# A change to a kernel

A Trainium2 kernel in raw Bass. Each change is traced through the code before it is run; then its result is given, and at the end why.

## The inputs

From the reference program:

~~~python
D_MODEL = 1024
BATCH = 1
SEQ = 512
DEPTH = 1
HEAD_DIM = 64
N_HEADS = 8
N_KV_HEADS = 2
GROUP = N_HEADS // N_KV_HEADS
WINDOW = 128
BLOCK = 128
ATTN_SCALE = HEAD_DIM ** -0.5
ATTN_WIDTH = N_HEADS * HEAD_DIM
KV_WIDTH = N_KV_HEADS * HEAD_DIM
CONV_GROUPS = 8
CONV_WIDTH = CONV_GROUPS * 64
CONV_K = 3
IN_WIDTH = ATTN_WIDTH + 2 * KV_WIDTH + 3 * CONV_WIDTH + 2 * D_MODEL
D_FF = 2816
FFN_CONV_K = 3
NORM_EPS = 1e-5
DEPTH_2 = 2
CHUNK = 64
MIX_WIDTH = D_MODEL
ATT_HEADS = 8
ATT_HEAD_DIM = 64
ATT_WIDTH = ATT_HEADS * ATT_HEAD_DIM
LEFT_CHUNKS = 8
BAND = (LEFT_CHUNKS + 1) * CHUNK
REL_CLIP = 256
RET_HEADS = 4
RET_HEAD_DIM = 128
RET_WIDTH = RET_HEADS * RET_HEAD_DIM
SPLIT_WIDTHS = (ATT_WIDTH, ATT_WIDTH, ATT_WIDTH, ATT_WIDTH,
                RET_WIDTH, RET_WIDTH, RET_WIDTH, RET_WIDTH)
IN_WIDTH_2 = sum(SPLIT_WIDTHS)
EPS = 1e-6
ROPE_BASE = 10000.0
NEG_INF = -1e30
_drawn_inputs = setup_inputs
def setup_inputs(seed=0):
    out = dict(first_inputs(seed))
    for name, value in second_inputs(seed + 1).items():
        if name != "x":
            out[name + "_2"] = value
    return out
def setup_inputs(seed=0):
    import zlib
    import numpy as np
    out = dict(_drawn_inputs(seed))
    spreads = {}
    factors = {'sinks': 7.599, 'ffn_norm': 2.922, 'rel_bias_2': 8.0, 'final_gain_2': 2.867}
    for name, (base, spread) in spreads.items():
        noise = np.random.default_rng([zlib.crc32(name.encode()), seed]).standard_normal(out[name].shape)
        drawn = base * np.exp(spread * noise) if base else spread * noise
        out[name] = __import__('jax').numpy.asarray(drawn.astype(out[name].dtype))
    for name, factor in factors.items():
        out[name] = (out[name] * factor).astype(out[name].dtype)
    return out
~~~

## The kernel

This version passes the check below. Parts that the changes do not touch are left out, as marked.

~~~python
from contextlib import ExitStack
import numpy as np
import concourse.bass as bass
from concourse import mybir
F32 = mybir.dt.float32
F32R = mybir.dt.float32r
I32 = mybir.dt.int32
ALU = mybir.AluOpType
ACT = mybir.ActivationFunctionType
P = 128
SEQ = 512
NB = SEQ // P
D = 1024
KT = D // P
D_FF = 2816
# ... lines 16 to 20 left out
RET_HEADS, RET_DIM = 4, 128
FF_PASSES = FT // 2
IN1, BRANCH, OUT1, UP, DOWN = 0, 34, 42, 50, 94
IN2, OUT2, LAYER_UNITS = 116, 148, 40
UNITS = IN2 + 2 * LAYER_UNITS
LAYERS = 2
# ... lines 27 to 31 left out
ROTATED_TILES = ("q0", "q1", "k0", "k1", "q2", "q3", "k2", "k3")
DOWN_ORDER = [0, 2, 1, 3, 4, 6, 5, 7]
# ... lines 34 to 43 stand in the diff
FIRST_UNITS = 4
def main_bank(u):
    if FIRST_UNITS <= u < FIRST_UNITS + 3:
        return u
    if ATT1 <= u < ATT1 + len(ROUNDS1) + 3:
        return (u - ATT1) % 3
    layer_unit = (u - IN2) % LAYER_UNITS
    if u >= IN2 and THREE_FIRST <= layer_unit < THREE_FIRST + THREE_UNITS:
# ... lines 52 to 58 left out
def shape_constants():
# ... lines 60 to 62 left out
    for h in range(RET_HEADS):
# ... lines 64 to 68 left out
        keys = np.exp((MIDDLE - P * np.arange(STATES)[None, :] - p) * log_g) * RET_DIM ** -0.5
# ... lines 70 to 74 left out
def two_pi_parts(scale):
    rest, parts = 2 * np.pi * scale, []
    for _ in range(5):
        unit = 2.0 ** (np.floor(np.log2(rest)) - 8)
# ... lines 79 to 86 left out
):
# ... lines 88 to 91 left out
    K = 1024
    placed = [base]
# ... lines 94 to 98 left out
    ident = keep("ident", [P, P], F32)
# ... lines 100 to 102 left out
    placed[0] = (placed[0] + 2 * K - 1) // (2 * K) * (2 * K)
# ... lines 104 to 106 left out
    h = keep("h", [P, KT, SEQ], F32)
    x_hi = keep("x_hi", [P, KT, SEQ], F32R)
# ... lines 109 to 119 stand in the diff
    gg = keep("gg", [P, KT], F32)
    sink_cols = keep("sink_cols", [P, 8], F32)
    consts = keep("consts", [P, N_CONSTS], F32)
    peak = keep("peak", [P, 2, 2, 2], F32)
    neg_peak = keep("neg_peak", [P, 2, 2, 2], F32)
    total = keep("total", [P, 2, 2, 2], F32)
    sink_exp = keep("sink_exp", [P, 2, 2, 2], F32)
    share = keep("share", [P, 2, 2, 2], F32)
# ... lines 128 to 131 left out
    def at(name, shape, dt, kb):
        size = int(np.prod(shape[1:])) * 4
        end = region + int(kb * K) + size
        assert end <= 229344, (name, end - 229344)
        return nc.alloc_sbuf_tensor_at(name, shape, dt, offset=region + int(kb * K))
# ... lines 137 to 151 left out
    q1 = at("q1", [P, 4, SEQ], F32, 64)
    k_twice = at("k_twice", [P, 2, SEQ], F32, 72)
# ... lines 154 to 162 stand in the diff
    g_hi = at("g_hi", [P, FT, SEQ], F32R, 0)
    g_lo = at("g_lo", [P, FT, SEQ], F32R, 44)
    up_in = at("up_in", [P, 2, SEQ + 2], F32, 88)
    gate_y = at("gate_y", [P, 2, SEQ], F32, 92.0625)
    val_y = squares
# ... lines 168 to 172 left out
    rv = at("rv", [P, NB, SEQ], F32, 44)
    rel = at("rel", [P, 8, SEQ], F32, 52)
# ... lines 175 to 183 stand in the diff
    decayed = at("decayed", [P, 2, SEQ], F32, 88)
    y_hi = at("y_hi", [P, KT, SEQ], F32R, 8)
# ... lines 186 to 188 left out
    turns_i = nc.alloc_sbuf_tensor_at("turns_i", [P, SEQ], I32, offset=squares_at)
    turns_f = nc.alloc_sbuf_tensor_at("turns_f", [P, SEQ], F32, offset=squares_at + 4 * SEQ)
    out_rows = at("out_rows", [P, NB, D], F32, 28)
    gain_row = at("gain_row", [P, D], F32, 76)
    main = [nc.alloc_psum_tensor(f"main{i}", [P, SEQ], F32) for i in range(4)]
# ... lines 194 to 212 stand in the diff
        return straight_pair[:, n % 2, :]
    def swapped(n):
        return swapped_pair[:, n % 2, :]
    def round_banks(n):
        return (aux[2], main[3]) if n % 2 else (aux[0], aux[1])
    def spans(steps, blocks):
        at, placed = 0, []
        for t, b in steps:
            width = P * len(blocks(b))
# ... lines 222 to 224 left out
    rounds1 = [spans(steps, lambda b: list(range(max(b - 1, 0), b + 1))) for steps in ROUNDS1]
    rounds2 = [spans(steps, lambda b: list(range(b + 1))) for steps in ROUNDS2]
# ... lines 227 to 231 left out
    def block_of(tile, b):
        return tile[:, b * P:(b + 1) * P]
# ... lines 234 to 237 left out
    def sem(name):
        return nc.alloc_semaphore(name)
# ... lines 240 to 282 left out
    peaked = sem("peaked")
# ... lines 284 to 291 stand in the diff
    attn_ready = sem("attn_ready")
# ... lines 293 to 341 left out
    class Steps:
# ... lines 343 to 345 left out
        def then(self, instruction):
            self.n += 1
            instruction.then_inc(self.semaphore, 1)
        def settle(self):
            self.engine.wait_ge(self.semaphore, self.counts.get(self.n, self.n))
# ... lines 351 to 363 left out
    ROWS = IN2 + LAYER_UNITS * (LAYERS - 1) + 32
# ... lines 365 to 370 stand in the diff
        if in_rows(u):
# ... lines 372 to 376 left out
    block_cm = nc.Block()
# ... lines 378 to 384 stand in the diff
        def load(slot, first, second):
            sp.dma_start(raw[:, slot, 0:4, :], first).then_inc(raw_loaded[slot], 16)
            sp.dma_start(raw[:, slot, 4:8, :], second).then_inc(raw_loaded[slot], 16)
        def projection(n, w, c0):
            panel(n, tile_rows(w, 0, 4, c0, 256), tile_rows(w, 4, 4, c0, 256))
        def x_chunk(c):
            sp.dma_start(x_rows[:, :, 256 * c:256 * c + 256],
                         x[0, :, 256 * c:256 * c + 256].rearrange("(b p) d -> p b d", p=P))\
                .then_inc(x_loaded[c], 16)
        def small_loads():
            rows = lambda v: v.rearrange("(t p) -> t p", p=P)
            sp.dma_start(vec_rows[C_BIN:C_FFN, :], rows(b_in[0])).then_inc(vec_loaded, 16)
            sp.dma_start(vec_rows[C_FFN:C_FIN, :], rows(ffn_norm[0])).then_inc(vec_loaded, 16)
            sp.dma_start(vec_rows[C_FIN:C_GAIN, :], rows(final_norm)).then_inc(vec_loaded, 16)
            sp.dma_start(vec_rows[C_GAIN:C_FGAIN, :],
                          norm_gain_2.rearrange("l (t p) -> (l t) p", p=P)).then_inc(vec_loaded, 16)
            sp.dma_start(vec_rows[C_FGAIN:C_CONV, :], rows(final_gain_2)).then_inc(vec_loaded, 16)
# ... lines 402 to 405 left out
            sp.dma_start(sink_cols[:], sinks.to_broadcast((P, 8))).then_inc(vec_loaded, 16)
            sp.dma_start(bias_rows[:], rel_bias_2.rearrange("l h r -> (l h) r")).then_inc(bias_loaded, 16)
# ... lines 408 to 422 left out
        for i in range(2, 17):
            projection(i, w_in[0], IN1_TILES[2 * i] * P)
            if i == 6:
                sp.wait_ge(band_ready, 1)
                sp.dma_start(band_rows, band[:]).then_inc(band_stored, 16)
# ... lines 428 to 432 left out
        with sp.Fori(0, FF_PASSES) as i:
            counts = snapped(sp, [4 * i + UP - 2, 4 * i + UP])
            columns = snapped(sp, [256 * i, 256 * i + D_FF])
            for part in range(2):
                halves = [w_up[0][512 * j:512 * j + 512, bass.ds(columns[part], 256)]
                          .rearrange("(k p) c -> p k c", p=P) for j in range(2)]
                sp.wait_ge(lo_ready, counts[part])
                load((UP // 2 + part) % 2, *halves)
        for i in range(11):
# ... lines 442 to 447 left out
            sp.wait_ge(lo_ready, 2 * n - 2)
            for j in range(2):
                dst = raw[:, n % 2, 4 * j:4 * j + 4, :].rearrange("p (k c) n -> p k (c n)", c=2)
# ... lines 451 to 456 stand in the diff
                             tile_rows(w, 2 * (pair + e), 2, column, 512)).then_inc(raw_loaded[n % 2], 16)
        for layer in range(LAYERS):
            n0 = (IN2 + LAYER_UNITS * layer) // 2
# ... lines 460 to 468 left out
        sp.wait_ge(rotated, 8 * LAYERS)
        sp.dma_start(gain_row[:], final_gain_2.rearrange("(a d) -> a d", a=1).to_broadcast((P, D)))\
            .then_inc(gain_loaded, 16)
        for b in range(NB):
            rows = slice(b * P, (b + 1) * P)
            sp.wait_ge(right_ready, b + 1)
            sp.dma_start(out[0, rows, 512:], out_rows[:, b, 512:]).then_inc(out_stored, 16)
            sp.wait_ge(left_ready, b + 1)
            sp.dma_start(out[0, rows, 0:512], out_rows[:, b, 0:512]).then_inc(out_stored, 16)
        sp.wait_ge(out_stored, 32 * NB)
    @block.tensor
    def _(pe):
        def products(u, bank, rows, right_hi, right_lo, first, last, waits=None):
# ... lines 482 to 522 left out
        def spread_factor(index):
            pe.wait_ge(diagonal_ready, index + 1)
            if index == 3:
                pe.wait_ge(factor_ready, 3)
            spread_diagonal().then_inc(factor_spread, 1)
        def turn_v():
            for b in range(NB):
# ... lines 530 to 557 stand in the diff
                key = keys(t)[:, blocks[0] * P:(blocks[-1] + 1) * P]
# ... lines 559 to 577 stand in the diff
                pe.transpose(main[3][:, 0:P], ident[:], ident[:])
        warm_up(3)
        pe.wait_ge(mix_loaded, 16)
        pe.transpose(aux[3][:, 0:KT], vec_rows[0:KT, :], ident[0:KT, 0:KT]).then_inc(vec_turned, 1)
# ... lines 582 to 612 left out
        for a in range(2):
            done = pe.transpose(aux[0][:, 128 + 66 * a:194 + 66 * a], tap_rows[:, a, :],
                                ident[0:66, 0:66])
# ... lines 616 to 618 left out
        def slot1(r):
            if r == 0:
# ... lines 621 to 635 stand in the diff
                turn_v()
        for u in range(BRANCH, OUT1):
            operands_wait(u)
            if u == BRANCH:
                pe.wait_ge(attn_ready, 4)
                pe.wait_ge(conv_ready, 4)
                pe.wait_ge(mixed_read, len(ROUNDS1))
# ... lines 643 to 683 left out
        for layer in range(LAYERS):
            u0 = IN2 + LAYER_UNITS * layer
            def slot2(r, layer=layer, u0=u0):
                if r == 0 and layer == LAYERS - 1:
                    pe.wait_ge(h_copied, KT)
                for t in range(4):
                    if t in [step[0] for m in rounds_scored(r, ROUNDS2) for step in ROUNDS2[m]]:
# ... lines 691 to 697 stand in the diff
                    pe.wait_ge(ret_decayed, n)
                for b in range(NB):
                    done = pe.matmul(block_of(aux[0], b), block_of(rk[:, head, :], b),
                                     block_of(rq[:, head, :], b), start=True, stop=True)
# ... lines 702 to 820 left out
        for v in range(6):
            pe.wait_ge(lo_ready, ROWS + v + 1)
            for k in (2 * (v % 4), 2 * (v % 4) + 1):
                if v < 4:
                    pe.wait_ge(y_ready, KT * (LAYERS - 1) + k + 1)
# ... lines 826 to 838 left out
    def _(act):
        steps = Steps(act, scalar_step)
# ... lines 841 to 846 left out
        def split(u, loaded=None, done=None):
# ... lines 848 to 853 left out
            act.activation(w_hi[:, u % 4, :, :], raw_unit(u), ACT.Copy).then_inc(hi_ready, 1)
        def input_tile(n, k, gain):
            act.activation(x_hi[:, k, :], h[:, k, :], ACT.Copy, scale=gain).then_inc(x_hi_ready, 1)
            square(n, k)
        def square(n, k, two=False):
# ... lines 859 to 861 left out
            if two:
                if n > 2 * KT + 1:
                    act.wait_ge(final_added, n - 2 * KT - 1)
                act.activation(gained[:, n % 2, :], h[:, k, :], ACT.Square,
                               scale=cols[:, C_FIN + k:C_FIN + k + 1])
            act.activation(squares[:, n % 2, :], h[:, k, :], ACT.Square)\
                .then_inc(sq_ready, 1)
        def norm_root(index, norms):
            act.wait_ge(norm_inverted, index + 1)
            act.activation(r_tok[:, 0:norms, :], r_tok[:, 0:norms, :], ACT.Sqrt).then_inc(root_ready, 1)
        def spread(index, target):
            act.wait_ge(factor_spread, index + 1)
            act.activation(target, aux[3][:], ACT.Copy).then_inc(factor_ready, 1)
        def exps(n, r, spans, soft, sinks=False):
            for half in range(2):
# ... lines 877 to 902 stand in the diff
            act.activation(w_hi[:, u, rows, :], raw[:, u // 2, rows, (u % 2) * P:(u % 2 + 1) * P],
                           ACT.Copy).then_inc(hi_ready if half else half_hi, 1)
        def round_x(k):
            act.wait_ge(x_turned, k + 1)
            act.activation(x_hi[:, k, :], aux[k % 4][:], ACT.Copy, scale=cols[:, C_MIX + k:C_MIX + k + 1])\
# ... lines 908 to 930 left out
        split(6)
# ... lines 932 to 945 stand in the diff
            bias = cols[:, C_BIN + tile:C_BIN + tile + 1]
            if u < 6:
                act.wait_ge(bank_empty, u + 1)
                row = q1[:, u, :] if u < 4 else k_raw[:] if u == 4 else v_raw[:]
                if u == 4:
                    steps.then(act.activation(row, row, ACT.Identity, bias=bias))
                    steps.settle()
# ... lines 953 to 957 left out
                else:
                    act.activation(row, row, ACT.Identity, bias=bias).then_inc(biased, 1)
            if u == 9:
                act.wait_ge(v_turned, 1)
                turned_v = aux[3][:].rearrange("p (b g d) -> p b g d", b=NB, g=2)
                act.activation(v_rows[:], turned_v, ACT.Copy).then_inc(v_ready, 1)
            if u in (10, 11, 16, 17):
                act.wait_ge(bank_empty, u + 1)
                act.activation(cx[:, u % 2, :], cx[:, u % 2, :], ACT.Identity, bias=bias)\
                    .then_inc(biased, 1)
            if u in (11, 12, 17, 18):
# ... lines 969 to 976 stand in the diff
                tile = 8 * g + m
                done = act.activation(gates[:, tile, :], gates[:, tile, :], ACT.Sigmoid,
                                      bias=cols[:, C_BIN + 18 + tile:C_BIN + 19 + tile])
            done.then_inc(gate_ready, 1)
        open_gates(0)
        for u in range(BRANCH, OUT1):
# ... lines 983 to 988 left out
            act.activation(merged_hi[:, m, :], gates[:, m, :], ACT.Copy).then_inc(merged_hi_ready, 1)
# ... lines 990 to 1000 left out
        def finish_value(part, k, count):
            act.wait_ge(g_made, count)
            act.activation(g_hi[:, bass.ds(k, 1), :].rearrange("p k s -> p (k s)"), val_y[:, part, :],
                           ACT.Copy).then_inc(g_hi_ready, 1)
        def feed_forward(i, first):
# ... lines 1006 to 1008 left out
            before, now, after = snapped(act, [2 * i - 1, 2 * i, 2 * i + 1])
# ... lines 1010 to 1013 left out
            for part in range(4):
# ... lines 1015 to 1020 left out
                if not first:
                    act.wait_ge(g_made if part < 2 else g_ready, (before, now)[part % 2])
                if part == 0:
                    steps.settle()
                act.activation((gate_y if part < 2 else val_y)[:, part % 2, :],
                               up_in[:, part % 2, 2:SEQ + 2], ACT.Copy,
                               scale=last_taps[:, 0, part // 2, part % 2:part % 2 + 1])\
# ... lines 1028 to 1042 left out
        for u in range(DOWN, IN2):
# ... lines 1044 to 1051 left out
            if panel in (5, 10):
                n0 = (0 if panel == 5 else 4) + 2 * c
                for n in (n0, n0 + 1):
                    k = DOWN_ORDER[n]
                    act.wait_ge(bank_empty, DOWN + n + 1)
                    act.activation(x_hi[:, k, :], h[:, k, :], ACT.Copy, scale=gg[:, k:k + 1])\
# ... lines 1058 to 1060 left out
                if u >= IN2 - 2:
                    split(u + 4)
# ... lines 1063 to 1069 stand in the diff
                if phase >= 1 and head < RET_HEADS:
                    act.wait_ge(ret_state_made, STATES * n + phase)
                    act.activation(block_of(states(head), phase - 1), aux[1][:, 0:P], ACT.Copy)\
                        .then_inc(ret_state_ready, 1)
                if phase == 0 and 1 <= head <= RET_HEADS:
                    act.wait_ge(ret_read, n)
                    for b in range(NB):
                        done = act.activation(block_of(decayed[:, (head - 1) % 2, :], b),
# ... lines 1078 to 1083 left out
                if phase == 0 and head >= 2:
                    act.wait_ge(ret_turned, n - 1)
                    act.activation(rq[:, head - 2, :], aux[3][:], ACT.Copy).then_inc(ret_normed, 1)
# ... lines 1087 to 1100 left out
            for i in range(32):
                u = u0 + i
                if i == 3:
                    act.wait_ge(root_ready, 3 + layer)
                    for b in range(NB):
# ... lines 1106 to 1109 left out
                        act.activation(v2[:, b, :], main[b][:], ACT.Copy,
                                       scale=r_tok[:, 1 - layer, b:b + 1]).then_inc(bank_empty, 1)
                slot(2 * i)
                if 17 <= i < 25:
                    n = 8 * layer + i - 17
# ... lines 1115 to 1120 stand in the diff
                slot(2 * i + 1)
                if layer == LAYERS - 1 and TURN_H <= i < TURN_H + KT:
                    k = i - TURN_H
                    act.wait_ge(h_turned, k + 1)
                    act.activation(h[:, k, :], aux[k % 2][:], ACT.Copy).then_inc(h_copied, 1)
# ... lines 1126 to 1147 left out
            act.activation(y_hi[:, 7, :], gate2[:, (u0 + 31) % 4, :], ACT.Copy).then_inc(y_hi_ready, 1)
# ... lines 1149 to 1167 left out
        for b in range(NB):
# ... lines 1169 to 1178 left out
            act.activation(out_rows[:, b, 0:512], out_rows[:, b, 0:512], ACT.Copy,
                           scale=r_tok[:, 0, b:b + 1]).then_inc(left_ready, 1)
    @block.vector
    def _(dve):
        steps = Steps(dve, vector_step)
# ... lines 1184 to 1192 left out
        def input_rest(n, k, gain):
            dve.wait_ge(x_hi_ready, n + 1)
            dve.scalar_tensor_tensor(x_lo[:, k, :], h[:, k, :], gain, x_hi[:, k, :].bitcast(F32),
                                     ALU.mult, ALU.subtract).then_inc(x_ready, 1)
        def invert_norm(index, eps, two=False):
            dve.wait_ge(norm_summed, index + 1)
# ... lines 1199 to 1205 left out
            dve.reciprocal(r_tok[:, norms, :], r_tok[:, norms, :]).then_inc(norm_inverted, 1)
        def make_diagonal(which, ready=diagonal_ready):
# ... lines 1208 to 1211 left out
            for b in range(NB):
                done = dve.scalar_tensor_tensor(diag_lo[:, b, :], ident[:], r_tok[:, which, b:b + 1],
                                                diag_hi[:, b, :].bitcast(F32), ALU.mult, ALU.subtract)
            done.then_inc(ready, 1)
        def apply_factor(u, target, scale=None):
            if scale is None:
                dve.tensor_tensor(target, all_banks[main_bank(u)][:], factor[:], ALU.mult).then_inc(bank_empty, 1)
            else:
                dve.scalar_tensor_tensor(target, all_banks[main_bank(u)][:], scale, factor[:], ALU.mult, ALU.mult)\
                    .then_inc(bank_empty, 1)
# ... lines 1222 to 1229 stand in the diff
                        start(t, half), ALU.add, ALU.max, peak[:, n % 2, half, step:step + 1])
                done.then_inc(peaked, 1)
            for half in range(2):
                dve.wait_ge(peaked, 2 * n + half + 1)
                steps_of = slice(0, len(spans))
                dve.tensor_scalar(neg_peak[:, n % 2, half, steps_of], peak[:, n % 2, half, steps_of],
                                  -1.0, None, ALU.mult).then_inc(peak_ready, 1)
        def read_mixed(n, target):
            dve.wait_ge(mixed, n - n % 2 + 2)
# ... lines 1239 to 1258 stand in the diff
            dve.wait_ge(hi_ready if half else half_hi, u + 1)
            rows = slice(4 * half, 4 * half + 4)
# ... lines 1261 to 1299 left out
        dve.tensor_copy(band[:, 0:383], bias_rows[:, 129:512])
        dve.tensor_copy(band[:, 383:BAND], bias_rows[:, 512:513].to_broadcast((16, 256)))
# ... lines 1302 to 1311 stand in the diff
            dve.wait_ge(attn_hi_ready, t + 1)
            dve.tensor_tensor(attn_lo[:, t, :], q1[:, t, :], attn_hi[:, t, :].bitcast(F32),
                              ALU.subtract).then_inc(attn_ready, 1)
        def convolve(t, slot):
# ... lines 1316 to 1327 left out
            for j in (1, 0):
                steps.settle()
                steps.then(dve.scalar_tensor_tensor(conv_f[:], conv_in[:, j:SEQ + j], tap(j), conv_f[:],
                                                    ALU.mult, ALU.add))
            steps.settle()
            dve.scalar_tensor_tensor(conv_f[:], cb[:, slot, :], bias_b, conv_f[:], ALU.add, ALU.mult)\
# ... lines 1334 to 1336 left out
            dve.tensor_tensor(conv_lo[:, t, :], conv_f[:], conv_hi[:, t, :].bitcast(F32),
# ... lines 1338 to 1345 stand in the diff
            target = targets[u] if u < 12 else targets[u - 6] if u < 18 else gates[:, u - 18, :]
# ... lines 1347 to 1349 left out
            if u in (11, 12, 17, 18):
# ... lines 1351 to 1358 stand in the diff
            dve.tensor_tensor(merged_lo[:, m, :], gates[:, m, :], merged_hi[:, m, :].bitcast(F32),
                              ALU.subtract).then_inc(merged_ready, 1)
        for u in range(BRANCH, OUT1):
# ... lines 1362 to 1364 left out
            steps.then(dve.tensor_tensor(gates[:, m, :], main[u % 4][:], gates[:, m, :], ALU.mult))
# ... lines 1366 to 1375 left out
        def add_residual(u, k, bank):
            dve.tensor_tensor(h[:, k, :], bank, h[:, k, :], ALU.add).then_inc(bank_empty, 1)
# ... lines 1378 to 1389 left out
        def convolve_ff(part, bank, tile, pair):
# ... lines 1391 to 1397 left out
            dve.scalar_tensor_tensor(target, up_in[:, part % 2, 0:SEQ], tap(0), target,
                                     ALU.mult, ALU.add).then_inc(up_made, 1)
            if part >= 2:
                dve.wait_ge(up_made, tile)
                dve.wait_ge(silu_ready, pair)
                dve.tensor_tensor(target, target, gate_y[:, part % 2, :], ALU.mult).then_inc(g_made, 1)
# ... lines 1404 to 1409 left out
        def feed_forward(i, first):
            units = snapped(dve, [4 * i + UP + j for j in range(9)])
            tiles = snapped(dve, [4 * i + j for j in range(-1, 4)])
            two_before, before, now, after = snapped(dve, [2 * i + j for j in range(-2, 2)])
# ... lines 1414 to 1454 left out
        def rotary_step(step):
# ... lines 1456 to 1463 left out
            else:
# ... lines 1465 to 1474 left out
                dve.tensor_scalar(cos_t[:], turns_f[:], -1.0, float(np.float32(np.pi / 2)),
                                  ALU.mult, ALU.add).then_inc(angle_ready, 1)
# ... lines 1477 to 1509 left out
        for layer in range(LAYERS):
            u0 = IN2 + LAYER_UNITS * layer
            def slot2(r, layer=layer):
                first = len(ROUNDS1) + len(ROUNDS2) * layer
# ... lines 1514 to 1520 stand in the diff
                           lambda t, half: NO_MAX, soft2)
                for m in rounds_mixed(r, rounds2):
                    read_mixed(first + m, mixed_tile(q2, ROUNDS2[m]))
            def ret_slot(r, layer=layer):
# ... lines 1525 to 1529 left out
                if phase == 0 and head < RET_HEADS:
# ... lines 1531 to 1537 left out
                    dve.tensor_tensor(split_blocks(key_rows(head)), split_blocks(aux[1][:, P:]),
                                      fall.rearrange("p (b o) -> p b o", o=1).to_broadcast((P, STATES, P)),
                                      ALU.mult).then_inc(ret_k_ready, 1)
                    dve.tensor_tensor(rq[:, head, P:], rq[:, head, P:], decay[:, head, P:], ALU.mult)\
                        .then_inc(ret_q_ready, 1)
                if phase == 1 and head >= 1:
# ... lines 1544 to 1547 left out
                    dve.reciprocal(r_tok[:, 0, :], r_tok[:, 0, :]).then_inc(ret_inverted, 1)
# ... lines 1549 to 1577 left out
            for i in range(32):
# ... lines 1579 to 1583 left out
                if i == 7:
                    for b in range(NB):
# ... lines 1586 to 1589 left out
                        dve.tensor_scalar(rv[:, b, :], main[b][:], r_tok[:, 1 - layer, b:b + 1], None,
                                          ALU.mult).then_inc(bank_empty, 1)
# ... lines 1592 to 1663 left out
        for b in range(NB):
# ... lines 1665 to 1670 left out
            dve.reciprocal(r_tok[:, 0, b:b + 1], r_tok[:, 0, b:b + 1]).then_inc(row_inverted, 1)
            dve.wait_ge(row_root, b + 1)
            dve.scalar_tensor_tensor(wide(out_rows[:, b, 512:]), h_rows(1, b), r_tok[:, 0, b:b + 1],
                                     wide(gain_row[:, 512:]), ALU.mult, ALU.mult).then_inc(right_ready, 1)
    @block.gpsimd
    def _(pool):
        steps = Steps(pool, pool_step)
# ... lines 1678 to 1684 left out
        steps.then(pool.affine_select(out=window[:], in_=window[:], compare_op=ALU.is_gt, fill=MASKED,
                                      base=0, pattern=[[1, 256]], channel_multiplier=-1))
        steps.settle()
        steps.then(pool.affine_select(out=window[:], in_=window[:], compare_op=ALU.is_ge, fill=MASKED,
                                      base=P, pattern=[[-1, 256]], channel_multiplier=1))
# ... lines 1690 to 1709 left out
        for layer in range(LAYERS):
            pool.wait_ge(rel_loaded, 16 * (layer + 1))
            pool.memset(rel[0:64, :, 0:64], MASKED).then_inc(masked, 1)
            for n in range(8 * layer, 8 * layer + 8):
# ... lines 1714 to 1716 left out
                steps.then(pool.tensor_tensor(swapped(n), swapped(n), sin_t[:], ALU.mult))
                steps.settle()
# ... lines 1719 to 1725 stand in the diff
                gather((3 + layer) * KT, 3 + layer)
    block_cm.__exit__(None, None, None)
_INS = ["x", "mix_norm", "w_in", "b_in", "sinks", "conv_w", "w_attn_branch", "w_conv_branch", "w_out",
# ... lines 1729 to 1749 left out
~~~

## The check

Each version is built for the chip and then run in the instruction-level simulator with its race detector on. The run must end, and the outputs must be finite and agree with the reference within bounds. A version can fail by a data race, a semaphore race, a deadlock, NaN or inf, wrong values, a read of memory that it has not written, or a refusal by the build. The simulator fills memory that was never written with NaN and refuses most reads of bytes that still belong to an earlier tile.

## Change 1, to the kernel above

~~~diff
--- before.py
+++ after.py
@@ -34,10 +34,11 @@
 ROUNDS1 = [[(t, 2 * j), (t, 2 * j + 1)] for t in range(4) for j in range(2)]
 ROUNDS2 = [steps for t in (0, 2) for steps in
            ([(t, 0), (t, 2)], [(t, 3)], [(t + 1, 0), (t + 1, 2)], [(t, 1), (t + 1, 1)], [(t + 1, 3)])]
-ATT2_SLOTS = [92 + 6 * r + (8 if r >= 4 else 0) for r in range(len(ROUNDS2) + 3)]
+ATT1_SLOTS = [156 + 18 * (r // 2) + 10 * (r % 2) for r in range(len(ROUNDS1) + 3)]
+ATT2_SLOTS = [92 + 13 * (r // 2) + 8 * (r % 2) + (6 if r >= 4 else 0) for r in range(len(ROUNDS2) + 3)]
 STATES = NB - 1
 MIDDLE = SEQ // 2
-ATT1 = 20
+ATT1 = 19
 C_MIX, C_BIN, C_FFN, C_FIN, C_GAIN, C_FGAIN, C_CONV = 0, 8, 42, 50, 58, 74, 82
 N_COLS = 94
 THREE_FIRST, THREE_UNITS = 8, 15
@@ -109,11 +110,14 @@
     x_lo = keep("x_lo", [P, KT, SEQ], F32R)
     factor = keep("factor", [P, SEQ], F32)
     diag_hi = keep("diag_hi", [P, NB, P], F32R)
+    placed[0] = (placed[0] + K - 1) // K * K
     sum_sq_at = placed[0]
     sum_sq = keep("sum_sq", [P, 2, SEQ], F32)
     diag_lo = nc.alloc_sbuf_tensor_at("diag_lo", [P, NB, P], F32R, offset=sum_sq_at + 4 * SEQ)
     squares_at = placed[0]
     squares = keep("squares", [P, 2, SEQ], F32)
+    assert squares_at == sum_sq_at + 4 * K
+    both_sums = nc.alloc_sbuf_tensor_at("both_sums", [P, 2, 2 * SEQ], F32, offset=sum_sq_at)
     taps = keep("taps", [P, 132], F32)
     last_taps = keep("last_taps", [P, 1, 2, 2], F32)
     early_taps = keep("early_taps", [P, 2, 2, 2], F32)
@@ -154,9 +158,9 @@
     v_rows = at("v_rows", [P, NB, 2, 64], F32, 76)
     k_raw = at("k_raw", [P, SEQ], F32, 80)
     v_raw = at("v_raw", [P, SEQ], F32, 82)
-    soft1_half = at("soft1_half", [P, 2, SEQ], F32, 88)
-    soft1_even = [at("soft1_even0", [P, 2, SEQ], F32, 36), at("soft1_even1", [P, 2, SEQ], F32, 44)]
-    turned1_pair = at("turned1_pair", [P, 2, 2, SEQ], F32, 80)
+    soft1_pair = [at("soft1_pair0", [P, 2, SEQ], F32, 36), at("soft1_pair1", [P, 2, SEQ], F32, 44)]
+    late_gates = at("late_gates", [P, 2, 2 * SEQ], F32, 24)
+    blocks_turned = at("blocks_turned", [P, 2, 4, SEQ // 2], F32, 80)
     window = at("window", [P, 256], F32, 94)
     merged_hi = at("merged_hi", [P, KT, SEQ], F32R, 64)
     merged_lo = at("merged_lo", [P, KT, SEQ], F32R, 80)
@@ -175,9 +179,9 @@
     decay = at("decay", [P, RET_HEADS, SEQ], F32, 68)
     cos_t = at("cos_t", [P, SEQ], F32, 92)
     sin_t = at("sin_t", [P, SEQ], F32, 94)
-    soft2_odd = [at("soft2_odd0", [P, 2, SEQ], F32, 32), at("soft2_odd1", [P, 2, SEQ], F32, 40)]
-    soft2_pair = at("soft2_pair", [P, 2, 2, SEQ], F32, 80)
-    turned2_half = at("turned2_half", [P, 2, SEQ], F32, 88)
+    soft2_pair = [at("soft2_pair0", [P, 2, SEQ], F32, 32), at("soft2_pair1", [P, 2, SEQ], F32, 40)]
+    rel_begin = at("rel_begin", [P, 2, 2 * SEQ], F32, 52)
+    swapped_on = at("swapped_on", [P, 4, 2 * SEQ], F32, 76)
     straight_pair = at("straight_pair", [P, 2, SEQ], F32, 16)
     swapped_pair = at("swapped_pair", [P, 2, SEQ], F32, 76)
     gate2 = at("gate2", [P, 4, SEQ], F32, 80)
@@ -194,19 +198,19 @@
     aux = [nc.alloc_psum_tensor(f"aux{i}", [P, SEQ], F32) for i in range(4)]
     all_banks = main + aux
     def soft1(r, half):
-        return (soft1_even + [soft1_half, squares])[r % 4][:, half, :]
+        return soft1_pair[r % 2][:, half, :]
     def soft2(r, half):
-        return soft2_odd[r % 2][:, half, :] if r % 4 >= 2 else soft2_pair[:, r % 2, half, :]
-    def turned1(r):
-        return turned1_pair[:, r % 2, :, :]
-    def turned2(r):
-        return squares if r % 2 else turned2_half
+        return soft2_pair[r % 2][:, half, :]
+    def turned1(n):
+        return late_gates[:] if n % 2 else both_sums[:]
+    def turned2(n):
+        return (both_sums[:], swapped_on[:, 0:4:3, :], both_sums[:], rel_begin[:], both_sums[:])[n]
     def mixed_columns(n, step):
         return slice((2 * (n % 2) + step) * P, (2 * (n % 2) + step + 1) * P)
     def rounds_scored(r, rounds):
         return (r, r + 1) if r % 2 == 0 and r < len(rounds) else ()
     def rounds_turned(r, rounds):
-        return (r - 3, r - 2) if r % 2 and 3 <= r < len(rounds) + 3 else ()
+        return (r - 2, r - 1) if r % 2 == 0 and 2 <= r < len(rounds) + 2 else ()
     def rounds_mixed(r, rounds):
         return (r - 4, r - 3) if r % 2 == 0 and 4 <= r < len(rounds) + 3 else ()
     def straight(n):
@@ -284,8 +288,11 @@
     peak_ready = sem("peak_ready")
     exp_ready = sem("exp_ready")
     probs_ready = sem("probs_ready")
+    sinks_less = sem("sinks_less")
+    sinks_exp = sem("sinks_exp")
+    shares_ready = sem("shares_ready")
     probs_turned = sem("probs_turned")
-    turned_ready = sem("turned_ready")
+    turned_ready = [sem(f"turned_ready{i}") for i in range(2)]
     mixed = sem("mixed")
     mixed_read = sem("mixed_read")
     attn_hi_ready = sem("attn_hi_ready")
@@ -365,6 +372,8 @@
     TURN_H = 3
     def h_rows(half, b):
         return h[:, 4 * half:4 * half + 4, b * P:(b + 1) * P]
+    def turned_count(n):
+        return 256 * (n // 4 + 1)
     def in_rows(u):
         return u >= ROWS or u >= IN2 and (u - IN2) % LAYER_UNITS < VALUE_UNITS
     def raw_unit(u):
@@ -378,7 +387,25 @@
     block = block_cm.__enter__()
     @block.sync
     def _(sp):
+        moves = [(ATT1_SLOTS[r + 2] / 8, r, turned1(r // 2)) for r in range(0, len(ROUNDS1), 2)]
+        for layer in range(LAYERS):
+            moves += [(IN2 + LAYER_UNITS * layer + ATT2_SLOTS[r + 2] / 8,
+                       len(ROUNDS1) + len(ROUNDS2) * layer + r, turned2(r // 2)) for r in range(0, len(ROUNDS2), 2)]
+        def move_blocks(n, turned):
+            sp.wait_ge(probs_turned, 2 * n + 4)
+            if n >= 4:
+                sp.wait_ge(mixed, n - 2)
+            for a in range(4):
+                for b in range(4):
+                    sp.dma_start(turned[32 * b:32 * b + 32, :, 256 * a:256 * a + 256],
+                                 blocks_turned[32 * a:32 * a + 32, :, b, :])\
+                        .then_inc(turned_ready[n // 2 % 2], 16)
+        def moves_before(n):
+            while moves and moves[0][0] < 2 * n - 6:
+                unit, r, turned = moves.pop(0)
+                move_blocks(r, turned)
         def panel(n, first, second):
+            moves_before(n)
             if n >= 2:
                 sp.wait_ge(lo_ready, 2 * n - 2)
             load(n % 2, first, second)
@@ -451,6 +478,7 @@
                 src = pair[j].rearrange("p k c n -> p k (c n)")
                 sp.dma_start(dst, src).then_inc(raw_loaded[n % 2], 16)
         def rows_panel(n, w, pair, column):
+            moves_before(n)
             sp.wait_ge(lo_ready, 2 * n - 2)
             for e in range(2):
                 sp.dma_start(raw[:, n % 2, 4 * e:4 * e + 4, :].rearrange("p (k r) c -> p k (r c)", k=2),
@@ -530,28 +558,19 @@
                 done = pe.transpose(aux[3][:, b * P:(b + 1) * P], v_raw[:, b * P:(b + 1) * P], ident[:])
             done.then_inc(v_turned, 1)
         def mix(n, spans, value, turned):
-            pe.wait_ge(turned_ready, n + 1)
+            groups = turned[:, n % 2, :].rearrange("p (a s) -> p a s", a=4)
+            pe.wait_ge(turned_ready[n // 2 % 2], turned_count(n))
             if n >= 2:
                 pe.wait_ge(mixed_read, n - n % 2)
             for step, (t, b, blocks, columns) in enumerate(spans):
                 for j, kb in enumerate(blocks):
                     for half in range(2):
                         rows = slice(64 * half, 64 * half + 64)
-                        column = columns.start + j * P
+                        at = P * half + columns.start // 4 + 32 * j
                         done = pe.matmul(aux[3][rows, mixed_columns(n, step)], value(t, kb, half),
-                                         turned[:, half, column:column + P],
+                                         groups[:, :, at:at + 32],
                                          start=j == 0, stop=j == len(blocks) - 1)
             done.then_inc(mixed, 1)
-        def turn(n, r, spans, soft, scored_behind):
-            if n >= 1:
-                pe.wait_ge(turned_ready, n - n % 2)
-            for half in range(2):
-                pe.wait_ge(probs_ready, 2 * n + half + 1)
-                if scored_behind:
-                    pe.wait_ge(peaked, 2 * (n + 2) + half + 1)
-                for j in range(spans[-1][3].stop // P):
-                    done = pe.transpose(block_of(round_banks(n)[half], j), block_of(soft(r, half), j), ident[:])
-                done.then_inc(probs_turned, 1)
         def score(n, spans, queries, keys):
             for t, b, blocks, columns in spans:
                 query = queries[:, t, b * P:(b + 1) * P]
@@ -559,19 +578,15 @@
                 for half in range(2):
                     if n >= 2 and columns.start == 0:
                         pe.wait_ge(peaked, 2 * (n - 2) + half + 1)
-                        if n >= 4:
-                            pe.wait_ge(turned_ready, n - 3)
                     rows = slice(64 * half, 64 * half + 64)
                     done = pe.matmul(round_banks(n)[half][:, columns], query[rows], key[rows], start=True, stop=True)
                     if columns == spans[-1][3]:
                         done.then_inc(scored, 1)
-        def attention_slot(r, first, rounds, queries, keys, value, soft, turned):
-            for m in rounds_turned(r, rounds):
-                turn(first + m, m, rounds[m], soft, m + 2 < len(rounds))
+        def attention_slot(r, first, rounds, queries, keys, value, turned):
             for m in rounds_scored(r, rounds):
                 score(first + m, rounds[m], queries, keys)
             for m in rounds_mixed(r, rounds):
-                mix(first + m, rounds[m], value, turned(m))
+                mix(first + m, rounds[m], value, turned(m // 2))
         pe.wait_ge(ident_ready, 1)
         def warm_up(times):
             for _ in range(times):
@@ -621,15 +636,15 @@
                 pe.wait_ge(v_ready, 1)
                 pe.wait_ge(bank_empty, emptied(ATT1 - 1))
             attention_slot(r, 0, rounds1, q1, lambda t: k_twice[:, t // 2, :],
-                           lambda t, kb, half: v_rows[:, kb, t // 2, :], soft1, turned1)
+                           lambda t, kb, half: v_rows[:, kb, t // 2, :], turned1)
         sum_norm(KT)
         pe.wait_ge(cols_ready, 2)
         for u in range(IN1 + FIRST_UNITS, BRANCH):
             def between(k, u=u):
                 if k == 4 and u == 5:
                     spread_factor(0)
-                if k == 4 and ATT1 <= u < ATT1 + len(ROUNDS1) + 3:
-                    slot1(u - ATT1)
+                if 8 * u + k in ATT1_SLOTS:
+                    slot1(ATT1_SLOTS.index(8 * u + k))
             project(u, 0, between)
             if u == 8:
                 pe.wait_ge(biased, 6)
@@ -691,7 +706,7 @@
                         pe.wait_ge(bank_empty, emptied(u0 + KEY_UNITS[t]))
                 attention_slot(r, len(ROUNDS1) + len(ROUNDS2) * layer, rounds2, q2, lambda t: k2[:, t, :],
                                lambda t, kb, half: v2[:, kb, t * P + 64 * half:t * P + 64 * half + 64],
-                               soft2, turned2)
+                               turned2)
             def ret_score(head, n):
                 pe.wait_ge(rotated, 8 * layer + ROTATED_TILES.index(f"k{head}") + 1)
                 if n:
@@ -877,26 +892,26 @@
                 act.wait_ge(peak_ready, 2 * n + half + 1)
                 for step, (t, b, blocks, columns) in enumerate(spans):
                     which = (slice(None), n % 2, half, slice(step, step + 1))
-                    if sinks:
-                        act.activation(sink_exp[which], sink_cols[:, 2 * t + half:2 * t + half + 1],
-                                       ACT.Exp, bias=neg_peak[which])
                     block = soft(r, half)[:, columns]
                     done = act.activation(block, block, ACT.Exp, bias=neg_peak[which],
                                           accum_out=total[which])
                 done.then_inc(exp_ready, 1)
-        def copy_turned(n, spans, turned):
-            if n >= 2:
-                act.wait_ge(mixed, n - 1)
-            width = spans[-1][3].stop
+            if sinks:
+                act.wait_ge(sinks_less, n + 1)
+                which = (slice(None), n % 2, slice(None), slice(0, len(spans)))
+                act.activation(sink_exp[which], sink_exp[which], ACT.Exp).then_inc(sinks_exp, 1)
+        def normalise(n, r, spans, soft):
+            act.wait_ge(shares_ready, n + 1)
             for half in range(2):
-                act.wait_ge(probs_turned, 2 * n + half + 1)
-                done = act.activation(turned[:, half, 0:width], round_banks(n)[half][:, 0:width], ACT.Copy)
-            done.then_inc(turned_ready, 1)
-        def attention_slot(r, first, rounds, soft, turned, sinks):
-            for m in rounds_turned(r, rounds):
-                copy_turned(first + m, rounds[m], turned(m))
+                for step, (t, b, blocks, columns) in enumerate(spans):
+                    block = soft(r, half)[:, columns]
+                    done = act.activation(block, block, ACT.Copy, scale=share[:, n % 2, half, step:step + 1])
+                done.then_inc(probs_ready, 1)
+        def attention_slot(r, first, rounds, soft, sinks):
             for m in rounds_scored(r, rounds):
                 exps(first + m, m, rounds[m], soft, sinks)
+            for m in rounds_scored(r - 1, rounds):
+                normalise(first + m, m, rounds[m], soft)
         def split_half(u, half):
             act.wait_ge(raw_loaded[u // 2] if half else half_loaded[u // 2], 16)
             rows = slice(4 * half, 4 * half + 4)
@@ -932,14 +947,15 @@
         split(7)
         spread(0, factor[:])
         def slot1(r):
-            attention_slot(r, 0, rounds1, soft1, turned1, True)
+            attention_slot(r, 0, rounds1, soft1, True)
         def attn_round(t):
             act.wait_ge(mixed_read, 2 * t + 2)
             act.activation(attn_hi[:, t, :], q1[:, t, :], ACT.Copy).then_inc(attn_hi_ready, 1)
         for u in range(IN1, BRANCH):
             tile = IN1_TILES[u]
-            if ATT1 <= u < ATT1 + len(ROUNDS1) + 3:
-                slot1(u - ATT1)
+            for r, steps_before in enumerate(ATT1_SLOTS):
+                if 8 * u < steps_before <= 8 * u + 8:
+                    slot1(r)
             act.wait_ge(unit_done, u + 1)
             if u >= FIRST_UNITS:
                 split(u + 4)
@@ -969,8 +985,9 @@
                 t = (11, 12, 17, 18).index(u)
                 act.wait_ge(conv_made, t + 1)
                 act.activation(conv_hi[:, t, :], conv_f[:], ACT.Copy).then_inc(conv_hi_ready, 1)
-            if u - ATT1 in (4, 6, 8, 10):
-                attn_round((u - ATT1 - 4) // 2)
+            for t in range(4):
+                if 8 * u < ATT1_SLOTS[2 * t + 4] <= 8 * u + 8:
+                    attn_round(t)
         def open_gates(m):
             act.wait_ge(bank_empty, 18 + 8 + m + 1)
             for g in range(2):
@@ -1063,7 +1080,7 @@
         for layer in range(LAYERS):
             u0 = IN2 + LAYER_UNITS * layer
             def slot2(r, layer=layer):
-                attention_slot(r, len(ROUNDS1) + len(ROUNDS2) * layer, rounds2, soft2, turned2, False)
+                attention_slot(r, len(ROUNDS1) + len(ROUNDS2) * layer, rounds2, soft2, False)
             def ret_slot(r, layer=layer):
                 head, phase = divmod(r, 4)
                 n = 4 * layer + head
@@ -1115,6 +1132,8 @@
                     act.wait_ge(bank_empty, emptied(u - 1))
                     if n >= 2:
                         act.wait_ge(rotated, n - 1)
+                    if i == 17:
+                        act.wait_ge(mixed, len(ROUNDS1) + len(ROUNDS2) * layer + 4)
                     act.activation(swapped(n)[0:64, :], straight(n)[64:128, :], ACT.Copy)
                     act.activation(swapped(n)[64:128, :], straight(n)[0:64, :], ACT.Copy)\
                         .then_inc(swap_ready, 1)
@@ -1222,8 +1241,8 @@
         def soften(n, r, spans, table, scale, start, soft):
             for half in range(2):
                 dve.wait_ge(scored, 2 * n + half + 1)
-                if n >= 4:
-                    dve.wait_ge(probs_turned, 2 * (n - 4) + half + 1)
+                if n >= 2:
+                    dve.wait_ge(probs_turned, 2 * (n - 2) + half + 1)
                 for step, (t, b, blocks, columns) in enumerate(spans):
                     done = dve.tensor_tensor_reduce(
                         soft(r, half)[:, columns], round_banks(n)[half][:, columns], table(t, b, half), scale,
@@ -1239,20 +1258,33 @@
             columns = slice(mixed_columns(n, 0).start, mixed_columns(n, target.shape[1] - 1).stop)
             mixed_rows = aux[3][:, columns].rearrange("p (e s) -> p e s", s=P)
             dve.tensor_copy(target, mixed_rows).then_inc(mixed_read, 1)
-        def normalise(n, r, spans, soft, with_sink):
+        def subtract_from_sinks(n, spans):
+            t, steps_of = spans[0][0], len(spans)
+            for half in range(2):
+                dve.wait_ge(peak_ready, 2 * n + half + 1)
+            sinks_of = sink_cols[:, 2 * t:2 * t + 2].rearrange("p (h o) -> p h o", o=1)
+            dve.tensor_tensor(sink_exp[:, n % 2, :, 0:steps_of], neg_peak[:, n % 2, :, 0:steps_of],
+                              sinks_of.to_broadcast((P, 2, steps_of)), ALU.add).then_inc(sinks_less, 1)
+        def find_shares(n, spans, with_sink):
             for half in range(2):
                 dve.wait_ge(exp_ready, 2 * n + half + 1)
             which = (slice(None), n % 2, slice(None), slice(0, len(spans)))
             if with_sink:
+                dve.wait_ge(sinks_exp, n + 1)
                 steps.then(dve.tensor_tensor(total[which], total[which], sink_exp[which], ALU.add))
                 steps.settle()
-            steps.then(dve.reciprocal(share[which], total[which]))
-            steps.settle()
+            dve.reciprocal(share[which], total[which]).then_inc(shares_ready, 1)
+        def turn(n, r, spans, soft):
+            if n >= 2:
+                before = n - n % 2 - 2
+                dve.wait_ge(turned_ready[before // 2 % 2], turned_count(before))
+            width = spans[-1][3].stop
             for half in range(2):
-                for step, (t, b, blocks, columns) in enumerate(spans):
-                    block = soft(r, half)[:, columns]
-                    done = dve.tensor_scalar(block, block, share[:, n % 2, half, step:step + 1], None, ALU.mult)
-                done.then_inc(probs_ready, 1)
+                dve.wait_ge(probs_ready, 2 * n + half + 1)
+                places = blocks_turned[:, r % 2, :, P * half:P * half + width // 4]
+                dve.transpose(places.rearrange("p b (k i) -> p k b i", i=32),
+                              soft(r, half)[:, 0:width].rearrange("p (k b j) -> p k b j", b=4, j=32))\
+                    .then_inc(probs_turned, 1)
         dve.wait_ge(vec_turned, 1)
         dve.tensor_copy(cols[:, C_MIX:C_MIX + KT], aux[3][:, 0:KT]).then_inc(cols_ready, 1)
         def split_half(u, half):
@@ -1302,10 +1334,13 @@
         dve.memset(band[:, BAND:BAND + 1], 0.0).then_inc(band_ready, 1)
         def slot1(r):
             for m in rounds_scored(r - 1, rounds1):
-                normalise(m, m, rounds1[m], soft1, True)
+                find_shares(m, rounds1[m], True)
+            for m in rounds_turned(r, rounds1):
+                turn(m, m, rounds1[m], soft1)
             for m in rounds_scored(r, rounds1):
                 soften(m, m, rounds1[m], lambda t, b, half: window[:, 0 if b else P:256], 0.125,
                        lambda t, half: sink_cols[:, 2 * t + half:2 * t + half + 1], soft1)
+                subtract_from_sinks(m, rounds1[m])
             for m in rounds_mixed(r, rounds1):
                 read_mixed(m, mixed_tile(q1, ROUNDS1[m]))
         def attn_rest(t):
@@ -1338,8 +1373,9 @@
                               ALU.subtract).then_inc(conv_ready, 1)
         dve.wait_ge(factor_ready, 1)
         for u in range(IN1, BRANCH):
-            if ATT1 <= u < ATT1 + len(ROUNDS1) + 3:
-                slot1(u - ATT1)
+            for r, steps_before in enumerate(ATT1_SLOTS):
+                if 8 * u < steps_before <= 8 * u + 8:
+                    slot1(r)
             dve.wait_ge(unit_done, u + 1)
             targets = [q1[:, 0, :], q1[:, 1, :], q1[:, 2, :], q1[:, 3, :], k_raw[:], v_raw[:],
                        cb[:, 0, :], cb[:, 1, :], cc[:, 0, :], cc[:, 1, :], cx[:, 0, :], cx[:, 1, :]]
@@ -1351,8 +1387,9 @@
                 t = (11, 12, 17, 18).index(u)
                 dve.wait_ge(bank_empty, u)
                 convolve(t, t % 2)
-            if u - ATT1 in (4, 6, 8, 10):
-                attn_rest((u - ATT1 - 4) // 2)
+            for t in range(4):
+                if 8 * u < ATT1_SLOTS[2 * t + 4] <= 8 * u + 8:
+                    attn_rest(t)
         def merged_rest(m):
             dve.wait_ge(merge_made, m + 1)
             dve.wait_ge(merged_hi_ready, m + 1)
@@ -1514,7 +1551,9 @@
                 if r == 0:
                     dve.wait_ge(masked, layer + 1)
                 for m in rounds_scored(r - 1, rounds2):
-                    normalise(first + m, m, rounds2[m], soft2, False)
+                    find_shares(first + m, rounds2[m], False)
+                for m in rounds_turned(r, rounds2):
+                    turn(first + m, m, rounds2[m], soft2)
                 for m in rounds_scored(r, rounds2):
                     soften(first + m, m, rounds2[m],
                            lambda t, b, half: rel[:, 2 * t + half, (b + 1) * P - 1::-1], 1.0,
@@ -1719,7 +1758,7 @@
                 pool.wait_ge(straight_ready, n + 1)
                 kind, head = ROTATED_TILES[n % 8]
                 if n % 8 == 4:
-                    pool.wait_ge(probs_turned, 2 * (len(ROUNDS1) + len(ROUNDS2) * layer + 8))
+                    pool.wait_ge(probs_turned, 2 * (len(ROUNDS1) + len(ROUNDS2) * (layer + 1)))
                 target = (rq if kind == "q" else rk)[:, int(head), :]
                 pool.tensor_tensor(target, straight(n), swapped(n), ALU.add).then_inc(rotated, 1)
             if layer < LAYERS - 1:
~~~

### Trace

1. The diff, hunk by hunk.
- Slots: `ATT1_SLOTS` is new, `ATT2_SLOTS` is respaced, and `ATT1` goes from 20 to 19.
- `sum_sq` is aligned to 1 KiB, and `both_sums` covers `sum_sq` and `squares`.
- First-attention buffers: `soft1_pair` at 36 and 44, `late_gates` at 24, `blocks_turned` at 80.
- Second-attention buffers: `soft2_pair` at 32 and 40, `rel_begin` at 52, `swapped_on` at 76.
- Selectors `soft1`, `soft2`, `turned1`, `turned2` and `rounds_turned` change.
- Semaphores `sinks_less`, `sinks_exp`, `shares_ready` and two `turned_ready` are added, with `turned_count`.
- Sync: `move_blocks` issues 16 DMAs per pair, called from `panel` and `rows_panel`.
- PE: `turn` is removed, `mix` reads a grouped AP, `score` loses a wait, and slots follow `ATT1_SLOTS`.
- ACT: one Exp for the sinks, `normalise` moves here, `copy_turned` goes, and a `mixed` wait appears at i == 17.
- DVE: `subtract_from_sinks`, `find_shares`, and `turn` by 32×32 transpose. Pool: a later `probs_turned` wait.

2. Does the new transpose reach the right address? The source view is `p (k b j)`, so query 32a+i lies on the partition and key 32b+j of block k in the free dimension. The Trainium skill (VectorE page) says the DVE transposes independent 32×32 blocks. The result lands at partition 32a+j, place b, column 128·half+32k+i. The DMA takes partitions 32a.. of place b to `turned[32 * b:32 * b + 32, :, 256 * a:256 * a + 256]`. Key 32b+j is now the partition and the column is 256a+128·half+32k+i. `mix` reads `groups[:, :, at:at + 32]` with `at = P * half + columns.start // 4 + 32 * j`. For start 128, j = 1 that gives 64, which is k = 2. Its output order is 32a+i, the query. The layout is correct. Both DMA sides are [32, 2, 256], and the partition comes from dim 0 only.

3. Does the DMA read unwritten bytes? Rounds 0, 2, 4 and 6 of ROUNDS1 have 1+2 = 3 blocks when j = 0, width 384, so columns 96..127 of each half stay untouched in `blocks_turned[:, 0]`. Rounds 1, 3, 5 and 7 have 4 blocks. Parity 0 occupies 80..84 KiB, exactly `k_raw` and `v_raw`, which were filled in units 4 and 5. The gap holds old finite data and `mix` never reads those columns. Every round of ROUNDS2 has width 512 (1+3, 4, 1+3, 2+2, 4). No NaN arises.

4. Semaphore arithmetic. Each pair adds 16·16 = 256. Pair n = 0 uses semaphore 0 with count 256, n = 2 semaphore 1 with 256, n = 4 semaphore 0 with 512. In the middle, n = 8 waits 768 on semaphore 0, the third pair there. Last, n = 26 is semaphore 1, after 2, 6, 10, 14, 18, 22: seventh, and 256·(6+1) = 1792. Can pair 4 help a wait for pair 0? Move 4 waits `probs_turned` 12, which follows `turn(2)` and its wait for 256, and `mixed` 2, which follows PE's waits. Only one pair's increments can meet each threshold.

5. Does the move overwrite anything? Even pairs of the first attention go to `both_sums`. Move 4 needs `mixed` ≥ 2, so pair 0 is consumed. Move 6 into `late_gates` needs `mixed` ≥ 4. In `blocks_turned`, `turn(2)` first waits on pair 0's full count, so the DMA read has ended.
`late_gates` is 24..32 KiB. If `gates` starts at 0 (its line is left out), these are tiles 12..15, units 30 to 33. DVE at u = 30 runs slot 10 first (240 < 246 ≤ 248), whose `read_mixed` waits `mixed` 8, then stores unit 30. That closes the reuse.

6. The first attention's queue order. Slots are 156, 166, 174, 184, 192, 202, 210, 220, 228, 238, 246. PE reaches 192 at u = 23, k = 8, while DVE and ACT handle it at u = 23 before that unit is emptied. Unit 23 uses bank 1 and its predecessor is 20, already emptied; unit 24 uses bank 2 after 21. PE can therefore reach the slot. Moves trigger before panels 28, 32, 34 and 36. The last needs `probs_turned` 16 from DVE slot 8 at u = 28, while its panel serves `split(36)` at iteration 32. The preceding panel wants `lo_ready` 32, a split of iteration 27. No cycle closes, provided the left-out branch panels use `panel`.

7. The second attention's slots are 92, 100, 105, 113, 124, 132, 137, 145, 150, 158, 163, 171, 176. Moves go before panels at relative units 20, 22, 24, 26 and 28. Move 2 waits for the turn at 124 (i = 15), and `mix` of rounds 2 and 3 is at 137 (i = 17). ACT at i = 17 waits `mixed` ≥ first+4 before writing `swapped`. PE needs nothing later from ACT for that mix: `score(6)` needs only the softening of round 4. How PE and ACT match odd slots such as 137 is left out.

8. Second-attention overlays. `swapped_on[:, 0:4:3, :]` is 76..80 and 88..92, leaving 80..88 for `blocks_turned`. Its only user is pair 2, and the wait of step 7 protects `swapped_pair`. `rel_begin` covers heads 0..3 of `rel`; pair 6 is written after `turn(7)`, while those heads are last read by `soften` of round 4. The loading of `rel` for layer 1 stands in left-out lines; if it keeps its place at the layer start, `lo_ready` puts it behind DVE slot 12. `soft2_pair` is protected from Pool by `probs_turned` for all ten rounds; that final turn is at i = 20, ahead of Pool's n%8 == 4.

9. Softmax handshakes. DVE writes `sink_exp` after both `peak_ready` counts; ACT waits `sinks_less`; `find_shares` waits `sinks_exp`. `share` of round n is written in the slot after `turn(n-2)`, which waited `probs_ready`, so ACT has finished reading. `total` is rewritten by `exps(n)` only after ACT passed `shares_ready` for n-2. `soften(n)` waits `probs_turned` of n-2, turned earlier in that slot. Same-engine addition then reciprocal has `steps.settle()`.

10. PSUM. The transposes have left the score banks, so `peaked` is sufficient protection for `score`. Is main[3] free at slot 0? Unit 19 now uses bank 0, the last main[3] user is 15, and `emptied(ATT1 - 1)` covers through 18. Unit 30 falls to the default, likely bank 2 after 27, and 31 to bank 3, emptied by DVE after slot 6. `project`'s own wait is left out; the old map also had three-unit reuse at 32 and 33, so it presumably handles this distance.

11. Space and legality. The alignment adds under 1 KiB; the total cannot be formed. `both_sums` is 8 KiB over two adjacent 4 KiB tensors, as the assert requires. The transpose is SBUF to SBUF with three free dimensions; rhs [128, 4, 32] gives 128 columns within one bank. The Trainium skill's DMA page asks for the full completion count before data is used, and both `mix` and `turn` wait for it.

12. No fault follows from the printed lines. The riskiest access is the DMA into `late_gates`, closed by DVE's `mixed` wait before unit 30 is stored. What remains is the hidden total of SBUF, the hidden slot matching, and hidden users of `sum_sq`. The forecast is a pass.

Verdict before the run: it passes the check (chance of passing: 77 in 100).

### Result

The version read memory that it had not written, or went out of bounds.

~~~text
RuntimeError: Attempt to read data for sbuf tensor blocks_turned_102 (id: 59) accessed memory that's potentially conflicting with
  - k_raw_97 (line 140, 
~~~

## Trying a fix

Step 3 of the trace found the gap. The message, cut after `k_raw_97 (line 140, `, refuses a read through `blocks_turned_102` of bytes owned by `k_raw`. The arithmetic is: rounds 0, 2, 4 and 6 have `width` 384, so `turn` writes 96 of the 128 columns of each half of `blocks_turned[:, 0]`. `move_blocks` copies all 256 columns of place b, so its DMA reads columns 96..127 and 224..255 at 80..84 KiB, where `k_raw` and `v_raw` were filled. That `mix` ignores those columns does not excuse the DMA. A repair must give the gap an owner before the move. Clearing it in `turn` inherits the waits that guard the neighbouring columns and is covered by the transpose's `probs_turned`. Narrower DMAs would change 256. Widening the transpose would read softmax columns that round 0 never wrote. All rounds of `ROUNDS2` are full.

~~~diff
--- before.py
+++ after.py
@@ -1282,4 +1282,6 @@
             for half in range(2):
                 dve.wait_ge(probs_ready, 2 * n + half + 1)
+                if width < SEQ:
+                    dve.memset(blocks_turned[:, r % 2, :, P * half + width // 4:P * half + P], 0.0)
                 places = blocks_turned[:, r % 2, :, P * half:P * half + width // 4]
                 dve.transpose(places.rearrange("p b (k i) -> p k b i", i=32),
~~~

The two memsets of a short round and its two transposes now cover every byte that the pair's DMAs read. They follow the `turned_ready` and `probs_ready` waits, and no count changes, because the transpose behind each memset still signals `probs_turned`. The memset and the transpose touch disjoint columns, so no wait is needed between them. The run stopped early, so a later overlay, such as `both_sums` or `late_gates`, or a slot deadlock may still hide behind this fault. Chance of passing: 72 in 100.

The patched version passed the check.

The run confirms that clearing the gap ends the refusal; the patched version was not run on a chip. The memset only quiets the check, since `mix` consumes none of those columns. "A repair must give the gap an owner" is too strong: DMAs limited to written columns would also do, with `turned_count` adapted. The clears of rounds 2, 4 and 6 repeat round 0's, unless a left-out line rewrites the gap. The memsets and transposes of a short round cover only that round's half of the DMA source; the two transposes of the pair's four-block round write the other half. In round 0 the memsets follow only `probs_ready`, because `turn` waits on `turned_ready` from `n >= 2` on.

## Why change 1 failed

The rule is the check's own: it "refuses most reads of bytes that still belong to an earlier tile", and it refused this DMA's read, whatever becomes of the data. Before the change no printed step of the attention rounds copied a staging buffer past the columns written for the round. `copy_turned` stopped at `0:width`, and `mix` read only columns inside that width.

The memset only satisfies the checker. On a chip the old finite values would be carried along unused (not run).

The trace in hindsight. Step 3 went wrong. It found the exact bytes, then closed the matter with "The gap holds old finite data and `mix` never reads those columns" and "No NaN arises." That tests only for NaN and for wrong values, while the DMA source `blocks_turned[32 * a:32 * a + 32, :, b, :]` is itself a read. The placements `at("k_raw", [P, SEQ], F32, 80)` and `at("blocks_turned", [P, 2, 4, SEQ // 2], F32, 80)` together with `width // 4` showed it before the run. Step 12 is false where it says "No fault follows from the printed lines". It ranked the DMA's write into `late_gates` as riskiest and never returned to its source.

Step 6 holds on recount of two slots: slot 8, at 228, is run by DVE and ACT at u = 28 because 224 < 228 ≤ 232, and slot 4, at 192, falls at u = 23 because 184 < 192 ≤ 192. The patched version leaves these slots as they were, and its run ended without a deadlock.

To carry over. When a copy or DMA starts to read more of a staging buffer laid over older tensors, compare its source range with all the bytes written under the new name up to that copy, beginning with the first one; a byte that still belongs to an older tensor is refused even if no later instruction uses it.
